# A change to a kernel

A Trainium2 kernel in raw Bass. Each change is traced through the code before it is run; then its result is given, and at the end why.

## The inputs

From the reference program:

~~~python
D_MODEL = 1024
BATCH = 1
SEQ = 256
DEPTH = 2
CHUNK = 64
Q_BLOCK = 128
MLA_HEADS = 8
MLA_NOPE = 64
MLA_ROPE = 32
MLA_V = 64
Q_LORA = 384
KV_LORA = 256
ROPE_THETA = 10000.0
SB_HEADS = 8
SB_DIM = 64
C_HEADS = 16
C_DIM = 64
LEFT_CHUNKS = 8
BAND = (LEFT_CHUNKS + 1) * CHUNK
REL_CLIP = 256
D_FF = -(-8 * D_MODEL // (3 * 256)) * 256
EVEN_IN = Q_LORA + KV_LORA + MLA_ROPE + 3 * SB_HEADS * SB_DIM
MIX_EVEN = MLA_HEADS * MLA_V + SB_HEADS * SB_DIM
MIX_ODD = C_HEADS * C_DIM
N_EVEN = (DEPTH + 1) // 2
N_ODD = DEPTH // 2
RMS_EPS = 1e-6
DEPTH_2 = 1
HEAD_DIM = 64
W_BR = D_MODEL // 2
N_BRANCH = 3
H_A = W_BR // HEAD_DIM
MOBA_BLOCK = 256
MOBA_TOPK = 3
MOBA_QCHUNK = 32
DIL_PAIRS = ((128, 1), (512, 4), (2048, 16))
N_DIL = len(DIL_PAIRS)
H_B = W_BR // HEAD_DIM
DIL_QCHUNK = 64
H_C = W_BR // HEAD_DIM
KV_C = 2
SWA_WINDOW = 128
N_BUCKETS = 32
REL_MAX_DIST = 2048
H_TOT = H_A + N_DIL * H_B + H_C
OFF_A = 0
OFF_B = H_A
OFF_C = H_A + N_DIL * H_B
EPS = 1e-6
def setup_inputs(seed=0):
    out = dict(first_inputs(seed))
    for name, value in second_inputs(seed + 1).items():
        if name != "x":
            out[name + "_2"] = value
    return out
def setup_inputs(seed=0):
    import zlib
    import numpy as np
    out = dict(_drawn_inputs(seed))
    spreads = {}
    factors = {'ev_g_cq': 8.0,
     'ev_g_ckv': 6.355,
     'od_rel_bias': 4.66,
     'ln_g_2': 8.0,
     'qk_g_2': 8.0,
     'sinks_2': 189.834,
     'rel_bias_2': 2.863}
    for name, (base, spread) in spreads.items():
        noise = np.random.default_rng([zlib.crc32(name.encode()), seed]).standard_normal(out[name].shape)
        drawn = base * np.exp(spread * noise) if base else spread * noise
        out[name] = __import__('jax').numpy.asarray(drawn.astype(out[name].dtype))
    for name, factor in factors.items():
        out[name] = (out[name] * factor).astype(out[name].dtype)
    return out
~~~

## The kernel

This version passes the check below. Parts that the changes do not touch are left out, as marked.

~~~python
import math
from contextlib import ExitStack
import numpy as np
import concourse.bass as bass
from concourse import mybir
P = 128
TB = 2
S = TB * P
D = 1024
KT = D // P
FF = 2816
FT = 256
# ... lines 13 to 37 left out
        self.bank = 0
# ... lines 39 to 43 left out
def build_program(nc, x, w_in0, w_uq, w_ukv, w_out0, w_qkv, rel_band, w_out1, w_gate, w_up, w_down, g_final,
# ... lines 45 to 52 left out
    with ctx:
# ... lines 54 to 186 left out
        unit_used = sem("unit_used")
# ... lines 188 to 202 left out
        qkT_done = sem("qkT_done")
        qkT_read = sem("qkT_read")
# ... lines 205 to 351 left out
        def _(pool):
# ... lines 353 to 375 left out
            def windows(rows, first, width, count):
                return bass.AP(rows.tensor, first, [[1, P], [width, count], [1, S]])
            pool.wait_ge(h_ready, 4)
            for g in range(2):
                pool.wait_ge(unit_used, FFN_UNITS[0] + 2 + 8 * g)
# ... lines 381 to 387 left out
            for g in range(2):
                pool.wait_ge(unit_used, FFN_UNITS[1] + 2 + 7 * g)
                pool.dma_start(bias[:, g, :, :], windows(rel_rows, 8 * g * REL, REL, 8)).then_inc(bias_full[g], 16)
            for g in range(2, 4):
                pool.wait_ge(unit_used, FFN_UNITS[1] + 2 + 7 * g)
# ... lines 393 to 423 left out
        def _(pe):
# ... lines 425 to 431 left out
            def half_unit(o, x_hi, x_lo, kts, parts, blk, first, last, inside=None):
# ... lines 433 to 436 left out
                for k, kt in enumerate(kts):
# ... lines 438 to 442 left out
                    mm(o, xh, wh[:, k, :], start=first and k == 0, stop=False)
# ... lines 444 to 448 left out
            def chunk_unit(x_hi, x_lo, kts, width, first, last, between=None, banks=acc[0:2], reads=0, inside=None):
                pe.wait_ge(lo_done, n.unit + 1)
                parts = unit_parts(len(kts), width)
                for blk in range(TB):
                    if between:
                        between(blk)
                    if first and reads is not None:
                        since(pe, acc_read, (n.chunk - reads) * 2 + (blk - 1))
                    done = half_unit(banks[blk][:, 0:width], x_hi, x_lo, kts, parts, blk, first, last,
# ... lines 458 to 460 left out
                done.then_inc(unit_used, 1)
# ... lines 462 to 464 left out
            def first_unit():
# ... lines 466 to 469 left out
                done.then_inc(unit_used, 1)
                n.next_unit()
            def second_unit():
                part_high_first(4, 0, 2, (first_hi, 4), (first_lo, 4))
                done = part_high_first(4, 2, 2, (hi_done, 2), (lo_done, 2))
                done.then_inc(unit_used, 1)
# ... lines 476 to 504 left out
            def proj_half(kts, blk, first, last, ahead=0):
# ... lines 506 to 509 left out
                for k, kt in enumerate(kts):
                    xh, xl = oT_hi[:, kt, tokens(blk)], oT_lo[:, kt, tokens(blk)]
                    for i, (xp, wp) in enumerate(((xh, wh), (xh, wl), (xl, wh))):
                        for half in range(2):
                            done = mm(acc[2 * blk + half][:, :], xp, wp[:, k, 512 * half:512 * half + 512],
                                      start=first and k == 0 and i == 0, stop=last and k == 1 and i == 2)
                if blk == 0 and last:
                    done.then_inc(proj_done, 1)
                if blk == 1:
                    done.then_inc(unit_used, 1)
                    n.next_unit()
            def proj_unit(kts, first, last):
                for blk in range(TB):
                    proj_half(kts, blk, first, last)
# ... lines 524 to 555 left out
            def closing_unit(kt0, ahead=0, norm=None, low=None):
# ... lines 557 to 561 left out
                def columns(bank, blk, cols, first=False):
                    for k, kt in enumerate((kt0, kt0 + 1)):
                        xh, xl = oT_hi[:, kt, tokens(blk)], oT_lo[:, kt, tokens(blk)]
                        for j, (xp, wp) in enumerate(((xh, wh), (xh, wl), (xl, wh))):
                            if low is not None and (blk, k, j) == (0, 0, 2):
                                pe.wait_ge(turned_lo, low)
                            done = mm(bank, xp, wp[:, k, cols], start=first and k == 0 and j == 0, stop=k == 1 and j == 2)
# ... lines 569 to 579 left out
                if norm is None:
                    columns(acc[3][:, 0:256], 1, last_parts[0]).then_inc(proj_done, 1)
                    columns(turn_banks[0][:, 0:256], 1, last_parts[1], first=True).then_inc(unit_used, 1)
                    return
                piece(1, 1).then_inc(unit_used, 1)
# ... lines 585 to 618 left out
                        mm(logit_tile("mla", i // 2)[:, i % 2, cols], qkT[rows, 2, q0:q0 + P], kT_mla[rows, 2, 0:P * blk + P],
                           start=blk == 0, stop=False, skip_group_check=True)
# ... lines 621 to 627 left out
                                done = mm(logit_tile("mla", t)[HD * half:HD * half + HD, j, cols], qkT[rows, t // 2, q0:q0 + HD],
                                          kT_mla[rows, t // 2, k0:k0 + P * blk + P], start=False, stop=True,
                                          skip_group_check=True)
# ... lines 631 to 693 left out
                        v = v_mla[:, blk, c0:c0 + HD] if kind == "mla" else value_columns(t, blk, c0, v_tile)
# ... lines 695 to 874 left out
            def halves(x_hi, x_lo, kts, width, first, last, between, banks=acc[0:2], reads=0, inside=None):
# ... lines 876 to 878 left out
                chunk_unit(x_hi, x_lo, kts, width, first, last, run, banks, reads, inside)
# ... lines 880 to 882 left out
            def output_piece(kt0, i, blk, halves=(0, 1), first=False, last=False, low=None):
# ... lines 884 to 887 left out
                for k, kt in enumerate((kt0, kt0 + 1)):
                    xh, xl = oT_hi[:, kt, tokens(blk)], oT_lo[:, kt, tokens(blk)]
                    for j, (xp, wp) in enumerate(((xh, wh), (xh, wl), (xl, wh))):
                        if low is not None and (k, j) == (0, 2):
                            pe.wait_ge(out_read, low)
                        for half in halves:
                            done = mm(acc[2 * blk + half][:, :], xp, wp[:, k, 512 * half:512 * half + 512],
                                      start=first and k == 0 and j == 0, stop=last and k == 1 and j == 2)
                return done
            def band_mixer():
# ... lines 898 to 927 left out
                output_piece(0, 0, 1, first=True)
                probs(6)()
                pe.wait_ge(acc_read, copied + 12)
                output_piece(0, 0, 0, first=True).then_inc(unit_used, 1)
                probs(7)()
                output_piece(2, 1, 0)
                pe.wait_ge(prT_act, pair0 + 6)
                pe.wait_ge(prT_dve, pair0 + 6)
                for t in range(4, 8):
                    vals(t)()
                output_piece(2, 1, 1).then_inc(unit_used, 1)
                pe.wait_ge(out_read, pair0 + 6)
                output_piece(4, 2, 0)
                output_piece(4, 2, 1).then_inc(unit_used, 1)
                n.pair = pair0 + 8
                pe.wait_ge(out_read, n.pair)
                closing_unit(6, 3, FFN1)
            def first_mixer():
                def stick_turns(t0, copied):
                    def run():
                        pe.wait_ge(acc_read, copied)
                        if t0:
                            pe.wait_ge(turned_lo, n.bank)
                        for j in range(2):
                            turn_tokens(t0 + j, (side_banks if t0 else turn_banks)[j])
                    return run
                def sb_logits(t):
                    return lambda: logits("sb", t, 0, 0)
                def sb_probs(t):
                    return lambda: turn_probs("sb", t, 0)
                def sb_values(t):
                    def run():
                        pe.wait_ge(acc_read, 10)
                        values("sb", t, 0)
                    return run
                def all_turned():
                    pe.wait_ge(prT_act, 4)
                    pe.wait_ge(prT_dve, 4)
                def turn_cq():
                    pe.wait_ge(acc_read, 4)
                    turn(lambda k, blk: cq[:, blk, P * k:P * k + P], 3, side_banks)
                def turn_ckv():
                    pe.wait_ge(acc_read, 8)
                    pe.wait_ge(qkT_read, 3)
                    turn(lambda k, blk: ckv[:, blk, P * k:P * k + P], 2, side_banks)
                def turn_queries():
                    pe.wait_ge(qk_ready, 1)
                    pe.wait_ge(logit_read, 4)
                    for i in range(2):
                        turn_two(q_nope, 2 * i, mla_banks[i])
                def turn_keys():
                    pe.wait_ge(qkT_read, 4 + 1)
                    pe.wait_ge(acc_read, 16)
                    turn_two(k_nope, 0, mla_banks[3])
                    pe.wait_ge(qkT_read, 4 + 2)
                    turn_rope(k_rope, 1, mla_banks[4])
                order = (4, 6, 0, 2)
                def out_piece(i, blk, halves=(0, 1), first=False, last=False, low=None):
                    return output_piece(order[i], i, blk, halves, first, last, low)
                none = ()
                first_unit()
                second_unit()
                n.chunk = n.chunk + 1
                halves(uT_hi, uT_lo, range(4), 384, True, False, (none, none), acc[2:4], None, stick_turns(0, 2))
                halves(uT_hi, uT_lo, range(4, 8), 384, False, True, ((sb_logits(0), sb_logits(1)), none), acc[2:4], None)
                chunk_of(512, none, none, (turn_cq,), (sb_probs(0),), reads=1)
                chunk_of(288, (sb_probs(1),), (stick_turns(2, 6),), none, (sb_logits(2), sb_logits(3)))
                chunk_of(512, none, none, (turn_ckv,), none)
                pe.wait_ge(turned_lo, n.bank - 1)
                halves(oT_hi, oT_lo, range(3), 384, True, True, (none, none))
                halves(oT_hi, oT_lo, range(3), 384, True, True, ((sb_probs(2),), none))
                pe.wait_ge(turned_lo, n.bank)
                halves(uT_hi, uT_lo, range(2), 512, True, True, ((sb_probs(3),), none))
                halves(uT_hi, uT_lo, range(2), 512, True, True,
                       ((all_turned, sb_values(0), sb_values(1), sb_values(2), sb_values(3)), (turn_queries,)))
                turn_rope(q_rope, 2, mla_banks[2])
                turn_keys()
                pe.wait_ge(lo_done, n.unit + 1)
                pe.wait_ge(out_read, 2)
                pe.wait_ge(qkT_read, 4 + 3)
                out_piece(0, 1, first=True)
                pe.wait_ge(acc_read, 18)
                turn_two(k_nope, 2, mla_banks[5])
# ... lines 1011 to 1021 stand in the diff
                out_piece(1, 1, (0,))
                turn_probs("mla", 1, 4)
                out_piece(1, 1, (1,)).then_inc(unit_used, 1)
                values("mla", 0, 4)
                values("mla", 1, 4)
                turn_probs("mla", 2, 4)
                pe.wait_ge(out_hi, 6)
                out_piece(2, 0, low=6)
                values("mla", 2, 4)
                turn_probs("mla", 3, 4)
                out_piece(2, 1, (0,))
                values("mla", 3, 4)
                out_piece(2, 1, (1,)).then_inc(unit_used, 1)
                n.pair = 8
                pe.wait_ge(out_read, 8)
                closing_unit(2, 3, FFN0)
            def swiglu(norm):
                n0, b0 = n.written, n.bank
                def step_unit(c, k0):
                    pe.wait_ge(lo_done, n.unit + 1)
                    step_ps = turn_ps if isinstance(c, int) and c == 0 else pair_ps
                    if k0 == 0 and not (isinstance(c, int) and c < 2):
                        pe.wait_ge(u_ready, n0 + c)
                    parts = unit_parts(4, 2 * FT)
                    for blk in range(TB):
                        done = half_unit(step_ps[:, blk, :], uT_hi, uT_lo, range(k0, k0 + 4), parts, blk,
                                         k0 == 0, k0 == 4)
                    done.then_inc(unit_used, 1)
                    n.next_unit()
                def turn_hidden(c):
                    pe.wait_ge(u_ready, n0 + c + 1)
                    since(pe, turned_lo, b0 + c)
                    turn(lambda k, blk: hid[:, blk, P * k:P * k + P], 2, turn_banks)
                def down(c, first, last):
                    pe.wait_ge(turned_lo, b0 + c + 1)
                    proj_unit((0, 1), first, last)
                def step(c, first):
                    step_unit(c, 0)
                    turn_hidden(c - 1)
                    step_unit(c, 4)
                    down(c - 1, first, False)
                def last_step(c):
                    step_unit(c, 0)
                    turn_hidden(c - 1)
                    step_unit(c, 4)
                    pe.wait_ge(turned_lo, b0 + c)
                    proj_half((0, 1), 0, False, False)
                    wh, wl = [w[:, n.slot, :].rearrange("p (k c) -> p k c", k=2) for w in (w_hi, w_lo)]
                    for k in range(2):
                        if k == 1:
                            turn_hidden(c)
                        xh, xl = oT_hi[:, k, tokens(1)], oT_lo[:, k, tokens(1)]
                        for xp, wp in ((xh, wh), (xh, wl), (xl, wh)):
                            for half in range(2):
                                done = mm(acc[2 + half][:, :], xp, wp[:, k, 512 * half:512 * half + 512],
                                          start=False, stop=False)
                    done.then_inc(unit_used, 1)
                    n.next_unit()
                step_unit(0, 0)
                step_unit(0, 4)
                step(1, True)
                u0 = n.unit
                with pe.Fori(2, NF - 1) as c:
                    n.unit = u0 + (c - 2) * 3
                    step(c, False)
                n.unit = u0 + 3 * (NF - 3)
                last_step(NF - 1)
                pe.wait_ge(turned_hi, b0 + NF)
                n.written, n.bank = n0 + NF, b0 + NF
                closing_unit(2, norm=norm, low=b0 + NF)
            turn_input()
            first_mixer()
            swiglu(MIX1)
            band_mixer()
            swiglu(LN2)
            first_group()
            project_and_attend("last", 36, 5, v_tiles[0], None, 3)
            project_and_attend("last", 42, 7, v_tiles[1], v_tiles[0], classes=True)
            project_and_attend_classes((512, 512, 512), 48, v_tiles[0], v_tiles[1], 9, classes=True)
            project_and_attend_classes((512, 512, 256), 54, v_tiles[1])
# ... lines 1102 to 1139 left out
        def _(act):
# ... lines 1141 to 1153 left out
            def round_unit(ahead=2, width=UNIT):
                slot = (n.slot + ahead) % RING
                act.wait_ge(raw_full[slot], raw_target(n, ahead))
                since(act, unit_used, n.unit + ahead - (RING - 1))
# ... lines 1158 to 1215 left out
            def copy_block(blk, copies):
                if blk == 0:
                    act.wait_ge(blk0_done, n.chunk + 1)
                else:
                    act.wait_ge(unit_used, n.unit)
# ... lines 1221 to 1365 left out
            def gates_and_attend(chunks, kind, head0, gains, after_gates, branch_turned):
# ... lines 1367 to 1372 left out
                def first():
                    exponentiate(kind, 0, pair0, head0)
                later = chunks[0](first)
# ... lines 1376 to 1634 left out
            def swiglu():
                n0, b0 = n.written, n.bank
                def gate(c):
                    act.wait_ge(unit_used, n.unit)
# ... lines 1639 to 1785 left out
        def _(dve):
# ... lines 1787 to 1842 left out
            def add_quarter(i, unit=0):
# ... lines 1844 to 1846 left out
                else:
                    dve.wait_ge(unit_used, n.unit + unit)
# ... lines 1849 to 1925 left out
            def normalise(kind, t, pair0):
                dve.wait_ge(prob_done, pair0 + (t + 1))
                link(v.reciprocal(rtotal[:, t % 2, :, :], total8[:, :, 2 * (t % 4):2 * (t % 4) + 2]))
                for blk in range(TB):
                    for j in range(2):
                        pr = probs_of(kind, t)[:, j, key_cols(blk)[0]]
                        done = v.tensor_scalar_mul(pr, pr, rtotal[:, t % 2, blk, j:j + 1])
                done.then_inc(normed, 1)
# ... lines 1934 to 1958 left out
            def band_mixer():
# ... lines 1960 to 1964 left out
                def norm(t):
                    normalise("band", t, pair0)
# ... lines 1967 to 2080 left out
            def gates_and_attend(kind, head0, bias_of, full, gate, first, weights, turned_split):
# ... lines 2082 to 2095 left out
                first()
# ... lines 2097 to 2105 left out
                n.pair = pair0 + 4
            def head_sums():
                n.squares = n.squares + 1
                dve.wait_ge(squared, n.squares)
                n.sums = n.sums + 1
                v.tensor_reduce(stat[:, 0, :], square[:, :, :].rearrange("p b (n d) -> p (b n) d", d=HD),
                                op=ALU.add, axis=AX.X).then_inc(summed, 1)
            def head_norm(i):
                def run():
                    dve.wait_ge(summed, n.sums)
                    sharpen(stat[:, 0, :], stat[:, 1, :], stat[:, 2, :], stat[:, 3, :], HD)
                    q = qkv[:, i, :, :].rearrange("p b (n d) -> p (b n) d", d=HD)
                    v.tensor_tensor(q, q, stat[:, 2, :].unsqueeze(2).broadcast_to([P, 16, HD]), ALU.mult)\
                        .then_inc(qk_ready, 1)
                    n.qk = n.qk + 1
                    dve.wait_ge(qk_ready, n.qk)
                return run
            n.sums, n.qk = 0, 0
            def rotate(x, t, rows, out):
                c, s = [cs[:, :, i, :].unsqueeze(2).broadcast_to([P, TB, rows, 32]) for i in range(2)]
                v.tensor_tensor(t[:, :, :, 0:16], x[:, :, :, 16:32], s[:, :, :, 0:16], ALU.mult)
                link(v.tensor_tensor(t[:, :, :, 16:32], x[:, :, :, 0:16], s[:, :, :, 16:32], ALU.mult))
                link(v.tensor_tensor(x, x, c, ALU.mult))
                return out(t)
            def first_mixer():
                def key_turns():
                    x = k_rot[:, :, :].unsqueeze(2)
                    def out(t):
                        for blk in range(TB):
                            done = v.tensor_tensor(k_rope[:, blk, :, :], x[:, blk, :, :].broadcast_to([P, 4, 32]),
                                                   t[:, blk, :, :].broadcast_to([P, 4, 32]), ALU.add)
                        link(done)
                    rotate(x, rot_t[:, :, 0:1, :], 1, out)
                def query_turns():
                    dve.wait_ge(acc_read, 14)
                    x = q_rope
                    rotate(x, rot_t, 8, lambda t: v.tensor_tensor(x, x, t, ALU.add).then_inc(qk_ready, 1))
                slot_step(1536)
                dve.wait_ge(consts, CONSTS)
                dve.wait_ge(eps_set, 2)
                slot_step()
                stick_odds(0)
                stick_odds(1)
                slot_step()
                stick_left(0)
                stick_weights(0)
                slot_step(1152)
                stick_left(1)
                stick_weights(1)
                slot_step(1152)
                split_banks(oT_hi, oT_lo, 0, 3, side_banks, CQ)
                copy_probs(0, 0, "sb")
                copy_probs(1, 0, "sb")
                slot_step()
                stick_odds(2)
                stick_odds(3)
                slot_step()
                stick_left(2)
                stick_weights(2)
                slot_step(1152)
                stick_left(3)
                stick_weights(3)
                split_banks(uT_hi, uT_lo, 0, 2, side_banks, CKV)
                slot_step(1152)
                latent_scales()
                dve.wait_ge(rel_stored, 16 * 3)
                key_turns()
                slot_step(1024)
                copy_probs(2, 0, "sb")
                slot_step(1024)
                query_turns()
                copy_probs(3, 0, "sb")
                slot_step()
                two_outputs("sb", 0, 0, 4)
                slot_step()
                two_outputs("sb", 2, 0, 4)
                slot_step()
                mask = lambda t, cols: m_chunk[:, back(cols)].unsqueeze(1).broadcast_to(
                    [P, 2, cols.stop - cols.start])
                scores("mla", 0, 4, mask)
# ... lines 2186 to 2196 stand in the diff
                normalise("mla", 2, 4)
                outputs("mla", 0, 4, 0)
                outputs("mla", 1, 4, 0)
                copy_probs(2, 4, "mla")
                normalise("mla", 3, 4)
                slot_step()
                copy_probs(3, 4, "mla")
                outputs("mla", 2, 4, 0)
                outputs("mla", 3, 4, 0)
                slot_step()
                n.pair = 8
                n.qk = 1
            def swiglu(norm):
                n0, b0, e0 = n.handed, n.bank, n.exps
                def gate(c):
                    dve.wait_ge(gate_exp, e0 + c + 1)
                    step_ps = turn_ps if isinstance(c, int) and c == 0 else pair_ps
                    gate_ps, up_ps = step_ps[:, :, 0:FT], step_ps[:, :, FT:2 * FT]
                    for blk in range(TB):
                        done = v.scalar_tensor_tensor(hid_g[:, blk, :], gate_ps[:, blk, :],
                                                      norms[:, norm, 7, blk:blk + 1], hid_e[:, blk, :],
                                                      ALU.mult, ALU.mult)
                    link(done)
                    since(dve, turned, b0 + c)
                    v.tensor_tensor(hid, up_ps, hid_g, ALU.mult).then_inc(u_ready, 1)
                def split_hidden(c, kt=0):
                    dve.wait_ge(turned_hi, b0 + c + 1)
                    lo, hi = [t[:, kt:kt + 2, :].rearrange("p k t -> p (k t)") for t in (oT_lo, oT_hi)]
                    v.tensor_tensor(lo, turn_ps[:, 0, :], hi.bitcast(f32), ALU.subtract).then_inc(turned_lo, 1)
                def step(c):
                    slot_step()
                    split_hidden(c - 1)
                    slot_step()
                    gate(c)
                    slot_step()
                slot_step()
                slot_step()
                gate(0)
                step(1)
                u0, own0 = n.unit, own[0]
                with dve.Fori(2, NF - 1) as c:
                    n.unit = u0 + (c - 2) * 3
                    own[0] = own0 + (c - 2)
                    step(c)
                n.unit, own[0] = u0 + 3 * (NF - 3), own0 + NF - 3
                slot_step()
                split_hidden(NF - 2)
                slot_step()
                gate(NF - 1)
                split_hidden(NF - 1, 2)
                slot_step()
                n.handed, n.bank, n.exps = n0 + NF, b0 + NF, e0 + NF
            def part_of(unit, k0, m, hi, count, lo):
                c = slice(512 * k0, 512 * (k0 + m))
                dve.wait_ge(hi, count)
                v.tensor_tensor(w_lo[:, unit, c], w_raw[:, unit, c], w_hi[:, unit, c].bitcast(f32), ALU.subtract)\
                    .then_inc(lo, 1)
            def input_part(i):
                bank, kt0, m = input_banks[i]
                split_banks(uT_hi, uT_lo, kt0, m, [bank], MIX0)
            dve.wait_ge(gains_full, 16)
            ln2, final = [gain_T[:, GAIN_COL[i]:GAIN_COL[i] + KT] for i in (LN2, FINAL)]
            v.tensor_tensor(ln2, ln2, final, ALU.mult).then_inc(gains_merged, 1)
            input_part(0)
            part_of(0, 0, 1, first_hi, 1, first_lo)
            input_part(1)
            part_of(0, 1, 1, first_hi, 2, first_lo)
            input_part(2)
            part_of(0, 2, 1, first_hi, 3, first_lo)
            part_of(0, 3, 1, hi_done, 1, lo_done)
            input_part(3)
            part_of(1, 0, 2, first_hi, 4, first_lo)
            input_part(4)
            part_of(1, 2, 2, hi_done, 2, lo_done)
            slot_step(1536)
            row_scales(MIX0, D)
            first_mixer()
            stream_norm(FFN0)
            swiglu(FFN0)
            stream_norm(MIX1)
# ... lines 2277 to 2419 left out
            dve.wait_ge(unit_used, n.unit)
# ... lines 2421 to 2427 left out
def bucket_runs():
    bucket = distance_buckets()
    first = P - 1
    assert (bucket[0:first] == 0).all() and (bucket[first:first + 16] == np.arange(16)).all()
    runs, c = [(0, first, 0, 1), (first, first + 16, 0, 16)], first + 16
# ... lines 2433 to 2459 left out
def kernel(**inputs):
# ... lines 2461 to 2464 left out
    first = {"w_in0": "ev_w_in", "w_uq": "ev_w_uq", "w_ukv": "ev_w_ukv",
# ... lines 2466 to 2468 left out
    arrays = {k: np.ascontiguousarray(inputs[v])[0] for k, v in first.items()}
# ... lines 2470 to 2483 left out
~~~

## The check

Each version is built for the chip and then run in the instruction-level simulator with its race detector on. The run must end, and the outputs must be finite and agree with the reference within bounds. A version can fail by a data race, a semaphore race, a deadlock, NaN or inf, wrong values, a read of memory that it has not written, or a refusal by the build. The simulator fills memory that was never written with NaN and refuses most reads of bytes that still belong to an earlier tile.

## Change 1, to the kernel above

~~~diff
--- before.py
+++ after.py
@@ -1011,11 +1011,10 @@
                 pe.wait_ge(qkT_read, 4 + 5)
                 pe.wait_ge(out_read, 4)
                 latent_logits(0, 4)
-                out_piece(0, 0, (0,), first=True)
                 pe.wait_ge(qkT_read, 4 + 6)
+                out_piece(0, 0, first=True).then_inc(unit_used, 1)
                 pe.wait_ge(logit_read, 4 + 2)
                 latent_logits(1, 4)
-                out_piece(0, 0, (1,), first=True).then_inc(unit_used, 1)
                 out_piece(1, 0)
                 pe.wait_ge(logit_read, 8)
                 turn_probs("mla", 0, 4)
@@ -2186,11 +2185,11 @@
                 scores("mla", 1, 4, mask)
                 tops("mla", 0, 4)
                 tops("mla", 1, 4)
+                normalise("mla", 0, 4)
                 scores("mla", 2, 4, mask)
                 scores("mla", 3, 4, mask)
-                normalise("mla", 0, 4)
+                normalise("mla", 1, 4)
                 tops("mla", 2, 4)
-                normalise("mla", 1, 4)
                 copy_probs(0, 4, "mla")
                 tops("mla", 3, 4)
                 copy_probs(1, 4, "mla")
~~~

### Trace

1. The diff, hunk by hunk. PE hunk: `out_piece(0, 0, (0,), first=True)` and `out_piece(0, 0, (1,), first=True)` become one two-half call after `pe.wait_ge(qkT_read, 4 + 6)`. Its `unit_used` increment now precedes `wait_ge(logit_read, 4 + 2)` and `latent_logits(1, 4)`. Banks are acc[0] and acc[1]. DVE hunk: `normalise("mla", 0, 4)` moves ahead of `scores` 2 and 3, and `normalise("mla", 1, 4)` ahead of `tops` 2. It touches rtotal, total8, the probabilities, `prob_done` and `normed`.

2. Which half moves relative to which wait? Half 0 writes acc[0] and moves later, past qkT_read 10, which removes no earlier wait. Half 1 writes acc[1] and moves earlier, ahead of logit_read 6 and latent_logits(1), but stays behind qkT_read 10.

3. Can acc[1] still hold something unread? The bank map is left out. The last projection writes acc[0:2], and acc_read 18 is waited on before `turn_two(k_nope, 2, mla_banks[5])`, which suits a mla_banks[5] lying over one of them. Its copy-out is the sixth qkT_read of this group, so 4 + 6 = 10. The new call follows that wait, which covers this alias for either half.

4. Could acc[1] be a logit bank, needing logit_read 6? `turn_queries` waits for logit_read 4 before mla_banks[0] and [1]; banks [3] and [4] wait for qkT_read 5 and 6, consistent with reuse of the first two. The logit_read 6 wait before latent_logits(1) fits the second group reusing the first group's logit banks. An acc[1] among them would have its running sum overwritten by turns or logits. In the old order half 1 followed latent_logits(1) and kept accumulating until closing_unit, while `scores` 2 and 3 still had to read those logits. That leaves only a bank used solely by the first logits as a danger, and the printed waits do not suggest one.

5. Accumulation flags: with k 0 and 1 and j 0 to 2, `start` is set at k == 0 and j == 0 once per half. The two halves are separate acc tiles. The Trainium skill says a first matmul clears its own 2 KiB bank on the written quadrants, so interleaving two banks does not clear one another. The interleave equals that of `out_piece(0, 1, first=True)`.

6. The unit release: unit_used for index 0 now fires on the last matmul of blk 0, half 1. Block 1 of the same unit was issued earlier with both halves. Matmuls complete in program order per the Trainium skill, so every read of that weight slot is finished. The next increment is still on `out_piece(1, 1, (1,))`; the count and order stay the same.

7. Can the DVE move form a cycle? normalise(0) waits for prob_done 4 + 1 = 5 and now blocks `scores` 2 and 3. PE needs logit_read 6 for latent_logits(1); scores 0 and 1 precede normalise(0), so 6 is reached. PE then goes on to wait for logit_read 8, given by scores 2 and 3. Does prob_done 5 need anything behind that? The ACT order is left out. If ACT rounds a weight unit before its exponential and needs the first release, that release now depends on neither logit_read 6 nor latent_logits(1). It needs qkT_read 10 and earlier events only. The second release sits after `turn_probs("mla", 0, 4)`, which presumably consumes normalised pair 0, so ACT could not have required it before exponential 0 in the passing order either.

8. normalise(1) waits for prob_done 6 before tops(2). `tops` 0 and 1 both precede it, so their inputs to ACT are out. Exponential 1 would have to wait behind pair 2's work to stall this; the pair index order 0, 1, 2, 3 argues against it, though the line is unseen.

9. DVE data: normalise(0) uses rtotal[:, 0] and total8 columns 0:2; normalise(1) uses rtotal[:, 1] and columns 2:4. The reciprocal is linked before its use as scalar, which closes the stale-scalar hazard. normalise(2) reuses rtotal slot 0 only after normalise(1), with linked instructions between. `normed` still rises in order 0, 1, 2, 3. Scores 2 and 3 formerly ran while pairs 0 and 1 were unnormalised; now they run after pair 0, so no new overwrite of pair 0 by a later write is avoided or lost except through unseen scratch, which would already have been overwritten in the old order.

10. Weighing: the riskiest access is acc[1] written before logit_read 6. `pe.wait_ge(qkT_read, 4 + 6)` covers the turned-bank alias, and its continued accumulation argues against a logit bank. The earlier prob_done wait is the other risk, eased by the earlier unit_used release. A pass is forecast, with deadlock as the leading residue.

Verdict before the run: it passes the check (chance of passing: 85 in 100).

### Result

The version passed the check. It also gave the right result on a Trainium2 chip.

## Why change 1 passed

A near version failed with a data race:

~~~text
PsumBankConflict: PSUM bank conflict (core 0): PE WRITE(acc1) and the earlier Activation READ(acc1) both use PSUM bank 1, partitions 0-31, and nothing orders them: the earlier instruction is Activation instruction #107 and engine PE is only synchronized with Activation instructions through #105.
Prior Instruction I-5050 : ACT Activation wait:S[qkT_done]>=10 out=[dt.float32@bias_set+4864:[[8192, 128], [1, 512]]] in=[dt.float32@acc1_set:[[512, 128], [1, 512]], 0, 1, 0] func=ActivationFunctionType.Copy  update:S[qkT_read]++1
[cut]
~~~

From that version to this one:

~~~diff
--- before.py
+++ after.py
@@ -1012,6 +1012,6 @@
                 pe.wait_ge(out_read, 4)
                 latent_logits(0, 4)
+                pe.wait_ge(qkT_read, 4 + 6)
                 out_piece(0, 0, first=True).then_inc(unit_used, 1)
-                pe.wait_ge(qkT_read, 4 + 6)
                 pe.wait_ge(logit_read, 4 + 2)
                 latent_logits(1, 4)
~~~

The place most easily broken is the first write to `acc[1]`. `turn_two(k_nope, 2, mla_banks[5])` fills a bank that ScalarE then copies out. The near version's message names it: the prior instruction I-5050 waits for `qkT_done` to reach 10, reads `acc1` and raises `qkT_read` by one. There `out_piece(0, 0, first=True).then_inc(unit_used, 1)` stood before `pe.wait_ge(qkT_read, 4 + 6)`, so PE wrote `acc1` while synchronized with Activation only through #105, and the copy is #107.

In this version the wait for 10 stands before the merged call, so both halves start after that copy. The kernel before the change had half 0, on `acc[0]`, ahead of the wait and half 1, on `acc[1]`, behind it. Merging is sound only on the late side.

The rule comes from the message and the PSUM page: two engines may not touch one bank and quadrant unordered, and a collision gives wrong data on the chip.

On DVE, both normalisations still follow `tops` 0 and 1 and keep their order. The passing run shows that the earlier `prob_done` waits close no cycle.

The trace in hindsight. The forecast was right. Step 3 decided it: the sixth copy-out of the group guards the `acc[0:2]` alias, and "The new call follows that wait". It left open which of the two banks; the message says `acc1`. Step 4 inferred from waits, with the bank map left out, that `acc[1]` is no logit bank; steps 7 and 8 guessed the ScalarE order. The passing run settles these as no race and no deadlock. Step 9's remark on unseen scratch also rested on left-out lines, and the run reported no wrong value.

To carry over. When matmuls into several PSUM banks are merged or moved across a semaphore wait, find which bank's last reader that wait covers, and check that every write to that bank still comes after it.
